# A change to a kernel

A Trainium2 kernel in raw Bass. Each change is traced through the code before it is run; then its result is given, and at the end why.

## The inputs

From the reference program:

~~~python
D_MODEL = 1024
BATCH = 1
SEQ = 256
DEPTH = 4
N_MIXERS = 3
N_MLA_LAYERS = (DEPTH + 2) // 3
N_SWA_LAYERS = (DEPTH + 1) // 3
N_FOX_LAYERS = DEPTH // 3
BLOCK = 128
NEG_INF = -1e30
RMS_EPS = 1e-6
LN_EPS = 1e-5
DEEPNORM_ALPHA = (2 * DEPTH) ** 0.25
DEEPNORM_BETA = (8 * DEPTH) ** -0.25
MLA_HEADS = 16
MLA_NOPE_DIM = 64
MLA_ROPE_DIM = 32
MLA_V_DIM = 64
MLA_Q_RANK = 384
MLA_KV_RANK = 256
ROPE_THETA = 10000.0
MLA_WIDTH = MLA_HEADS * MLA_V_DIM
MLA_IN = MLA_Q_RANK + MLA_KV_RANK + MLA_ROPE_DIM + MLA_WIDTH
SWA_Q_HEADS = 16
SWA_KV_HEADS = 4
SWA_GROUP = SWA_Q_HEADS // SWA_KV_HEADS
SWA_HEAD_DIM = 64
WINDOW = 128
SWA_WIDTH = SWA_Q_HEADS * SWA_HEAD_DIM
SWA_KV_WIDTH = SWA_KV_HEADS * SWA_HEAD_DIM
SWA_IN = 2 * SWA_WIDTH + 2 * SWA_KV_WIDTH
FOX_HEADS = 16
FOX_HEAD_DIM = 64
FOX_WIDTH = FOX_HEADS * FOX_HEAD_DIM
FOX_IN = 4 * FOX_WIDTH + FOX_HEADS
DEPTH_2 = 1
POOL_WINDOWS = (2, 4, 8, 16)
POOL_GROUPS = len(POOL_WINDOWS)
POOL_WIDTH = D_MODEL // 2
EPS = 1e-6
def setup_inputs(seed=0):
    out = dict(first_inputs(seed))
    for name, value in second_inputs(seed + 1).items():
        if name != "x":
            out[name + "_2"] = value
    return out
def setup_inputs(seed=0):
    import zlib
    import numpy as np
    out = dict(_drawn_inputs(seed))
    spreads = {}
    factors = {'mla_q_norm': 8.0,
     'mla_kv_norm': 8.0,
     'swa_sinks': 8.0,
     'b_ada_2': 4.449,
     'norm_mix_g_2': 8.0,
     'pool_scale_2': 3.227,
     'norm_ffn_g_2': 23.878,
     'norm_final_g_2': 7.813}
    for name, (base, spread) in spreads.items():
        noise = np.random.default_rng([zlib.crc32(name.encode()), seed]).standard_normal(out[name].shape)
        drawn = base * np.exp(spread * noise) if base else spread * noise
        out[name] = jnp.asarray(drawn.astype(out[name].dtype))
    for name, factor in factors.items():
        out[name] = (out[name] * factor).astype(out[name].dtype)
    return out
~~~

## The kernel

This version passes the check below. Parts that the changes do not touch are left out, as marked.

~~~python
import concourse.bass as bass
import numpy as np
from concourse import mybir
from contextlib import ExitStack
F32 = mybir.dt.float32
F32R = mybir.dt.float32r
U32 = mybir.dt.uint32
BF16 = mybir.dt.bfloat16
ALU = mybir.AluOpType
ACT = mybir.ActivationFunctionType
AX = mybir.AxisListType
P = 128
S = 256
B = S // P
D = 1024
KD = D // P
DEPTH = 4
# ... lines 18 to 21 left out
HEADS = 16
HD = 64
Q_RANK, KV_RANK, ROPE = 384, 256, 32
MLA_DK = HD + ROPE
MLA_IN = Q_RANK + KV_RANK + ROPE + D
LATENT = Q_RANK + KV_RANK
MLA_GATE = LATENT + ROPE
SWA_KV = 4
SWA_GROUP = HEADS // SWA_KV
WINDOW = 128
MOBA_HEADS = 8
AW = MOBA_HEADS * HD
# ... lines 34 to 36 left out
PEER_HEADS = 8
GT = 4
NKEYS = 128
TOPK = 16
HK = PEER_HEADS * TOPK
COLS = 512
CK = 4
# ... lines 44 to 50 left out
ADA_UNITS = 6 * D // COLS // DEPTH
# ... lines 52 to 96 left out
class Unit:
    def __init__(self, plan, kind, dst, how, ktiles=KD, cols=COLS, pieces=0, k0=0, col0=0, tiles=4, width=P, pair=None):
        self.kind, self.dst, self.how = kind, dst, how
        self.ktiles, self.cols, self.pieces, self.k0, self.col0 = ktiles, cols, pieces, k0, col0
        self.tiles, self.width = tiles, width
        self.n = len(plan)
        self.pair = self.n % PAIRS if pair is None else pair
        same = [u for u in plan if u.pair == self.pair]
        self.before = same[-1] if same else None
        last = plan[-1].count if plan else {"act": 0, "dve": 0}
        self.count = dict(last)
        self.pieces_done = (plan[-1].pieces_done if plan else 0) + pieces
# ... lines 109 to 121 left out
def build(nc, x_in, stream, table_in, bands_in, ln_in, mla_norm_in, sinks_in, wf_in, bf_in, c_in, bada_in, g2_in,
          pool_w_in, pool_scale_in, aug_in, keys_in, x_spill, mod_rows, out):
    n_chunks = stream.shape[0]
    with ExitStack() as ctx:
        def sb(name, shape, dt=F32):
            return ctx.enter_context(nc.sbuf_tensor(name, shape, dt))
        def sem(name):
            return ctx.enter_context(nc.semaphore(name))
# ... lines 130 to 150 left out
        c_col = sb("c_col", [P, KD])
        bf = sb("bf", [HEADS, 1])
        banks = ctx.enter_context(nc.psum_tensor("banks", [P, 8, COLS], F32))
# ... lines 154 to 174 left out
        mla = dict(h=cut(0, B, MLA_IN), q=cut(3392, B, HEADS * MLA_DK), kv=cut(6464, B, HEADS * 2 * HD),
                   k=cut(10560, B, HEADS * MLA_DK), qT=cut(13632, HEADS, S), kT=cut(17728, HEADS, S),
                   o=cut(10560, B, D), tmp=cut(27200, 4, HEADS, 16), g=cut(28224, LATENT))
        attn = dict(qT=cut(0, KD, S), kT=cut(2048, KD, S), v=cut(4096, B, D), gate=cut(6144, B, D),
                    o=cut(8192, B, D), aug=cut(13056, 2, S))
        aug = cut(13568, 2, S)
        forget = cut(10240, 3, S)[0:HEADS]
        ada_sum = [cut(21824, COLS), cut(32256, COLS), cut(26624, COLS)]
        moba = dict(mod=cut(0, 6, D), h=cut(6144, B, D), u=cut(8192, B, AW), q=cut(9216, B, AW), k=cut(10240, B, AW),
# ... lines 184 to 187 left out
        peer = dict(h=cut(6144, B, D), qT=cut(8192, 2 * PEER_HEADS, S), keys=cut(12288, 2 * PEER_HEADS * NKEYS),
                    scores=cut(28672, B, 2 * PEER_HEADS, NKEYS), pick=cut(22528, B, 3, HK),
# ... lines 190 to 206 left out
        def turn_units(dstT, tiles, width=P, how=COPY2, t_at=0):
            found = []
            for t0 in range(0, tiles, 4):
                n = min(4, tiles - t0)
                cuts = [(t_at + t0, t_at + t0 + min(n, 2))] + ([(t_at + t0 + 2, t_at + t0 + n)] if n > 2 else [])
                dst = [cut if dstT is None else dstT[0:width, cut[0]:cut[1]] for cut in cuts]
                found.append(Unit(plan, "turn", dst, how[:len(dst)], col0=t0, tiles=n, width=width))
            return found
        def split_turn_units(tiles, t_at=0):
            return turn_units(None, tiles, how=SPLIT2, t_at=t_at)
        def token_units(dst, width, how=COPY2, pieces=4, **k):
            return [Unit(plan, "token", [dst[:, b, c:min(c + COLS, width)] for b in range(B)], how,
                         cols=min(COLS, width - c), pieces=pieces, **k) for c in range(0, width, COLS)]
# ... lines 220 to 231 left out
        layers = []
        for l in range(DEPTH):
            kind = ("mla", "swa", "fox")[l % 3]
            L = dict(kind=kind, l=l)
            L["xT"] = split_turn_units(KD)
            if kind == "mla":
                L["w_in"] = token_units(mla["h"], MLA_IN)
                L["cT"] = split_turn_units(5)
# ... lines 240 to 252 stand in the diff
                L["f"] = [Unit(plan, "own", [forget[:, 0]], [("dve", "add_bias")])]
# ... lines 254 to 261 stand in the diff
        M = dict(kind="moba", l=DEPTH)
        M["hT"] = split_turn_units(KD)
        M["u"] = token_units(moba["u"], AW)
        M["q"] = token_units(moba["q"], AW)
        M["k"] = token_units(moba["k"], AW)
        M["v"] = token_units(moba["v"], AW)
        M["gates"] = token_units(moba["gates"], 2 * D, SIGM2)
        M["diffT"] = [Unit(plan, "own", [moba["diffT"][:, 0:2], moba["diffT"][:, 2:4]], COPY2)]
# ... lines 270 to 290 left out
        piece_landed = [sem(f"piece_landed{s}") for s in range(RAW * CK // PK)]
# ... lines 292 to 297 left out
        squares_ready, latent_ready, gate_silu = sem("squares_ready"), sem("latent_ready"), sem("gate_silu")
        q_roped, k_roped, k_built = sem("q_roped"), sem("k_roped"), sem("k_built")
        queries_turned = sem("queries_turned")
        scores_full, scores_taken, max_ready = sem("scores_full"), sem("scores_taken"), sem("max_ready")
        probs_ready, probsT_full, probsT_ready = sem("probs_ready"), sem("probsT_full"), sem("probsT_ready")
        out_full, out_taken = sem("out_full"), sem("out_taken")
        f_abs, f_exp, aug_ready = sem("f_abs"), sem("f_exp"), sem("aug_ready")
# ... lines 305 to 316 left out
        def wait_full(eng, unit):
            if unit.pieces:
                eng.wait_ge(piece_used, unit.pieces_done)
            else:
                eng.wait_ge(unit_full, unit.fulls)
        def wait_put(eng, units):
            for e in ("act", "dve"):
                counts = [part[e] for u in units for part in u.part_count if e in part]
                if counts:
                    eng.wait_ge(evac_sem[e], max(counts))
# ... lines 327 to 329 left out
        ADA_CHUNKS = ADA_UNITS * KD // CK
# ... lines 331 to 334 left out
        HALF = NKEYS // 2
        @block.sync
        def _(sp):
# ... lines 338 to 340 left out
            for L in layers:
# ... lines 342 to 347 left out
                for use, n in order:
                    for half in range(2):
# ... lines 350 to 352 left out
                        sp.dma_start(half_raw(s), stream[n][:, half * PIECE:(half + 1) * PIECE]).then_inc(piece_landed[s], 16)
# ... lines 354 to 361 left out
            with sp.Fori(at // RAW, n_chunks // RAW) as turn:
                for s in range(RAW):
                    for half in range(2):
                        sp.wait_ge(piece_lo, 2 * RAW * turn - 2 * RAW + 2 * s + half + 1 - 2 * DEPTH * ADA_CHUNKS)
                        sp.dma_start(half_raw(2 * s + half), stream[RAW * turn + s][:, half * PIECE:(half + 1) * PIECE]).then_inc(
# ... lines 367 to 372 left out
        def _(pool):
# ... lines 374 to 379 left out
            def rotate_queries(b):
# ... lines 381 to 389 left out
                pool.tensor_tensor(tmp[3], x1, sin, ALU.mult).then_inc(queries_turned, 1)
# ... lines 391 to 401 left out
            for l in range(DEPTH):
                for i in range(ADA_UNITS):
                    n = ADA_UNITS * l + i
                    if l:
                        pool.wait_ge(mod_stored, 16 * ADA_UNITS * l)
# ... lines 407 to 409 left out
                if layers[l]["kind"] == "mla":
                    pool.wait_ge(tables_loaded, 16)
                    pool.wait_ge(k_roped, l // 3 + 1)
                    wait_put(pool, layers[l]["q_up"])
# ... lines 414 to 422 left out
                for i in range(ADA_UNITS):
                    n = ADA_UNITS * l + i
                    wait_put(pool, [layers[l]["ada"][i // 2]])
# ... lines 426 to 435 left out
            pool.wait_ge(mod_stored, 16 * DEPTH * ADA_UNITS)
# ... lines 437 to 449 left out
        def _(pe):
# ... lines 451 to 458 left out
            def drop_piece(mm):
                piece[0] += 1
                mm.then_inc(piece_used, 1)
# ... lines 462 to 465 left out
            def project(unit, late=()):
                bank_free(unit)
                two = [bank_of(unit, 0), bank_of(unit, 1)]
                k = 0
                for _ in range(unit.pieces):
                    if k == KD // 2:
                        wait_put(pe, late)
                    w = take_piece()
                    for kt in range(min(PK, unit.ktiles - k)):
                        first, last = k == 0, k == unit.ktiles - 1
                        a = unit.k0 + k
                        if unit.kind == "token":
                            for b in range(B):
                                mm = parts_product(two[b][:, 0:unit.cols], [x[:, a, b * P:(b + 1) * P] for x in (xT_hi, xT_lo)],
                                                   [x[:, kt, 0:unit.cols] for x in w], first, last)
                        elif unit.kind == "feature":
                            for t in range(4):
                                mm = parts_product(two[t // 2][:, (t % 2) * S:(t % 2 + 1) * S],
                                                   [x[:, kt, t * P:(t + 1) * P] for x in w], [xT_hi[:, a], xT_lo[:, a]],
                                                   first and t % 2 == 0, last, skip_group_check=True)
                        else:
                            for t in range(2):
                                mm = parts_product(two[0][:, t * S:(t + 1) * S], [x[:, kt, t * P:(t + 1) * P] for x in w],
                                                   [xT_hi[:, a], xT_lo[:, a]], first and t == 0, last, skip_group_check=True)
                            for b in range(B):
                                mm = parts_product(two[1][:, b * 256:(b + 1) * 256],
                                                   [x[:, a, b * P:(b + 1) * P] for x in (xT_hi, xT_lo)],
                                                   [x[:, kt, 256:512] for x in w], first and b == 0, last, skip_group_check=True)
                        k += 1
                    drop_piece(mm)
            def turn(unit, src):
                bank_free(unit)
                for t in range(unit.tiles):
                    for b in range(B):
                        c = (unit.col0 + t) * unit.width
                        mm = pe.transpose(bank_of(unit, t // 2)[0:unit.width, (t % 2) * S + b * P:(t % 2) * S + (b + 1) * P],
                                          src[:, b, c:c + unit.width], ident)
                mm.then_inc(unit_full, 1)
            heads_done = [0]
            landed_place, place = [], 0
            for L in layers:
                landed_place += [place + L["chunks"] + RING // PK + n for n in range(ADA_CHUNKS)]
                place += L["chunks"] + ADA_CHUNKS + 2 * D // COLS
# ... lines 509 to 521 stand in the diff
                mm.then_inc(ada_used, 1)
            def ada_rows(l):
                pe.wait_ge(ada_summed, ADA_UNITS * (l + 1))
                pe.wait_ge(out_taken, heads_done[0])
                for i in range(ADA_UNITS):
# ... lines 527 to 550 stand in the diff
                    if g >= 1:
                        pe.wait_ge(probsT_ready, g)
                    for c in range(3):
                        mm = pe.transpose(banks[:, 6, c * P:(c + 1) * P], probs[:, g % 2, c * P:(c + 1) * P], ident)
                    mm.then_inc(probsT_full, 1)
                def outputs(h):
                    g = g0 + h
                    pe.wait_ge(probsT_ready, g + 1)
                    if g >= 1:
                        pe.wait_ge(out_taken, g)
                    o = banks[:, 7, 0:2 * HD]
                    pt = probsT[:, g % 2]
                    pe.matmul(o[:, 0:HD], pt[:, 0:P], v(h, 0), start=True, stop=True, skip_group_check=True)
                    pe.matmul(o[:, HD:2 * HD], pt[:, P:2 * P], v(h, 0), start=False, stop=False, skip_group_check=True)
# ... lines 565 to 575 stand in the diff
                    if i >= 2:
                        outputs(i - 2)
                heads_done[0] += heads
            pe.wait_ge(x_loaded, 16)
            pe.wait_ge(kept_loaded, 16)
            for L in layers:
                l = L["l"]
                for c, u in enumerate(L["xT"]):
# ... lines 584 to 587 left out
                if L["kind"] == "mla":
                    for i, u in enumerate(L["w_in"]):
                        project(u, L["xT"][1:] if i == 0 else ())
                    pe.wait_ge(latent_ready, l // 3 + 1)
                    for u in L["cT"]:
                        turn(u, mla["h"])
# ... lines 594 to 621 stand in the diff
                        project(u, L["xT"][1:] if i == 0 else ())
                    pe.wait_ge(wf_split, 1)
                    unit = L["f"][0]
                    bank_free(unit)
                    for k in range(KD):
# ... lines 627 to 638 stand in the diff
                for u in L["oT"]:
                    turn(u, o)
                wait_put(pe, L["oT"][0:1])
                for i, u in enumerate(L["out"]):
                    project(u, L["oT"][1:] if i == 0 else ())
                ada_rows(l)
            for c, u in enumerate(M["hT"]):
# ... lines 646 to 654 left out
            for g in range(PG):
                for b in range(B):
                    mm = pe.matmul(bank_of(unit, g // 2)[:, (g % 2) * S:(g % 2 + 1) * S], moba["u"][:, b, g * P:(g + 1) * P],
                                   moba["bands"][:, b, g], start=(g % 2 == 0 and b == 0), stop=(b == B - 1), skip_group_check=True)
            mm.then_inc(unit_full, 1)
# ... lines 660 to 662 left out
            for g in range(PG):
                mm = pe.matmul(bank_of(unit, g // 2)[:, (g % 2) * S:(g % 2 + 1) * S], moba["pw"][:, g], moba["diffT"][:, g],
                               start=(g % 2 == 0), stop=True, skip_group_check=True)
            mm.then_inc(unit_full, 1)
            pe.wait_ge(q_roped, 3)
            for u in M["qT"]:
                turn(u, moba["q"])
            pe.wait_ge(k_built, 3)
# ... lines 671 to 679 stand in the diff
            wait_put(pe, M["mixT"])
            for u in M["pool"]:
                project(u)
            wait_put(pe, M["oT"])
            for u in M["attn"]:
                project(u)
# ... lines 686 to 699 left out
            for j4, u in enumerate(E["scores"]):
                bank_free(u)
                for b in range(B):
                    for j in range(4):
                        mm = pe.matmul(bank_of(u, b)[:, j * P:(j + 1) * P], peer["qT"][:, 4 * j4 + j, b * P:(b + 1) * P],
                                       peer["keys"][:, (4 * j4 + j) * NKEYS:(4 * j4 + j + 1) * NKEYS], start=(j == 0), stop=True,
                                       skip_group_check=True)
                mm.then_inc(unit_full, 1)
            assert piece[0] == FIRST_U and FIRST_U % RING == 0
            def first_table(j, s):
# ... lines 710 to 712 left out
                for k in range(KD):
                    mm = parts_product(banks[:, s, 0:S], [x[:, k] for x in w], [xT_hi[:, k], xT_lo[:, k]], k == 0, k == KD - 1)
                mm.then_inc(piece_used, 1)
            def gates(m, s):
                pe.wait_ge(hot_ready, m + s + 1)
                pe.wait_ge(g_taken, m + s + 1)
                for t in range(GT):
                    for part in range(3):
                        mm = pe.matmul(banks[:, 4 + s % 2, t * HALF:(t + 1) * HALF], hot2[:, s % 2, t // 2, :, t % 2], hot1[:, s % 2, part, t // 2, :, t % 2],
                                       start=(t == 0 and part == 0), stop=(part == 2), skip_group_check=True)
                mm.then_inc(g_full, 1)
            def second_table(j, s):
                pe.wait_ge(piece_lo, FIRST_V + j + s + 1)
                pe.wait_ge(hidden_lo, j + s + 1)
                for b in range(B):
                    for d in range(D // COLS):
                        mm = parts_product(banks[:, 2 * b + d], [x[:, s, b * P:(b + 1) * P] for x in (xT_hi, xT_lo)],
                                           [x[:, s, d * COLS:(d + 1) * COLS] for x in (w_hi, w_lo)],
                                           False, False, skip_group_check=True)
                mm.then_inc(piece_used, 1)
            wait_put(pe, E["scores"])
# ... lines 734 to 737 left out
            pe.wait_ge(out_taken, heads_done[0])
            pe.wait_ge(probsT_ready, heads_done[0])
# ... lines 740 to 758 left out
        def _(act):
# ... lines 760 to 768 left out
            def split_ahead(pieces):
                while done[0] < pieces + RING:
                    if done[0] >= RING:
                        act.wait_ge(piece_used, done[0] - RING + 1)
                    earlier = sum(done[0] >= L["out"][0].pieces_done - L["out"][0].pieces + RING for L in layers)
                    split_piece(done[0] // RING * RING, done[0] % RING, earlier * ADA_LANDED // DEPTH)
                    done[0] += 1
            def evacuate(unit):
                split_ahead(unit.pieces_done - 1)
                evacuate_only(unit)
                split_ahead(unit.pieces_done)
            def evacuate_only(unit):
                for part, (engine, how) in enumerate(unit.how):
# ... lines 782 to 792 left out
                    if how == "pool_scale":
                        act.wait_ge(moba_loaded, 48)
                        for t in range(2):
                            ins = act.activation(xT_hi[:, dst[0] + t], bank_of(unit, part)[:, t * S:(t + 1) * S], ACT.Copy,
                                                 scale=moba["ps"][:, dst[0] + t:dst[0] + t + 1])
# ... lines 798 to 803 left out
                    if how == "scaled":
                        act.activation(dst, src, ACT.Copy, scale=HD ** -0.5).then_inc(evac_act, 1)
# ... lines 806 to 808 left out
            heads_done = [0]
            def attention(heads, kind, last_gate=None):
                g0 = heads_done[0]
                for i in range(heads + 1):
                    if i < heads:
                        g = g0 + i
                        act.wait_ge(max_ready, g + 1)
                        if g >= 2:
                            act.wait_ge(probsT_full, g - 1)
                        if g >= 4:
                            act.wait_ge(out_taken, g - 3)
                        if kind == "swa":
                            act.activation(sink_exp[:, g % 4], neg_max[:, g % 4], ACT.Exp, bias=sink[:, i:i + 1])
                        for b, (lo, hi) in enumerate(((0, P), (P, 3 * P))):
# ... lines 823 to 836 stand in the diff
                act.activation(small[:, 0:B], src, ACT.Sqrt, bias=small[:, eps:eps + 1], scale=scale).then_inc(dev_ready, 1)
            root = 0
            act.wait_ge(c_loaded, 16)
            act.activation(c_col[:, :], c_col[:, :], ACT.Silu).then_inc(c_silu, 1)
            act.wait_ge(eps_ready, 1)
            for L in layers:
# ... lines 843 to 846 left out
                if L["kind"] == "mla":
# ... lines 848 to 855 left out
                    act.activation(small[:, 14:16], small[:, 10:12], ACT.Sqrt, bias=small[:, 5:6],
                                   scale=1.0 / KV_RANK).then_inc(squares_ready, 1)
# ... lines 858 to 863 left out
                    ins.then_inc(gate_silu, 1)
                    act.wait_ge(k_roped, l // 3 + 1)
                    for b, u in enumerate(L["kv_up"]):
                        if b < B:
                            kh = mla["k"][:, b].rearrange("p (h d) -> p h d", d=MLA_DK)
                            ins = act.activation(kh[:, :, HD:],
                                                 mla["h"][:, b, LATENT:MLA_GATE].unsqueeze(1).broadcast_to([P, HEADS, ROPE]), ACT.Copy)
# ... lines 871 to 877 stand in the diff
                    for u in L["q"] + L["kv"] + L["gate"][:1]:
                        evacuate(u)
                    split_ahead(L["gate"][1].pieces_done - 1)
                    evacuate_only(L["gate"][1])
                else:
                    for u in L["q"]:
                        evacuate(u)
# ... lines 885 to 898 left out
            def mean_square(x):
# ... lines 900 to 904 left out
                act.activation(small[:, 0:B], small[:, 8:8 + B], ACT.Sqrt, bias=small[:, 5:6], scale=1.0 / D).then_inc(dev_ready, 1)
# ... lines 906 to 959 left out
            act.activation(small[:, 0:B], small[:, 8:8 + B], ACT.Sqrt, bias=small[:, 5:6], scale=1.0 / D).then_inc(dev_ready, 1)
        @block.vector
        def _(dve):
# ... lines 963 to 980 left out
            def split_ahead(pieces):
                while done[0] < pieces + RING:
                    split_next()
            def evacuate(unit):
                split_ahead(unit.pieces_done - 1)
                evacuate_only(unit)
                split_ahead(unit.pieces_done)
            def evacuate_only(unit):
                for part, (engine, how) in enumerate(unit.how):
# ... lines 990 to 993 left out
                    bank = bank_of(unit, part)
# ... lines 995 to 1038 left out
                    elif how == "gate1":
                        dve.wait_ge(evac_dve, unit.part_count[part]["dve"] - 1)
                        link(dve.tensor_tensor(gated[:, 0], src, moba["mod"][:, 2, unit.col0:unit.col0 + COLS], ALU.mult))
                        ins = dve.tensor_tensor(dst, dst, gated[:, 0], ALU.add)
                    ins.then_inc(evac_dve, 1)
            heads_done = [0]
            gated = s_sb[:, :, :].rearrange("p a n -> p (a n)")[:, 0:COLS].unsqueeze(1)
            def ada_unit(n):
# ... lines 1047 to 1055 stand in the diff
                        dve.wait_ge(scores_full, g0 + h - 1)
                    r = HD * (h % 2)
                    dve.tensor_scalar(attn["aug"][r:r + 48, h % 2], aug[r:r + 48, 0], const("headrow")[r:r + 48, h:h + 1], None,
                                      ALU.mult).then_inc(aug_ready, 1)
                def scale_mask(h):
                    g = g0 + h
                    if kind == "fox" and h + 1 < heads:
                        head_rows(h + 1)
                    dve.wait_ge(scores_full, g + 1)
                    if g >= 2:
                        dve.wait_ge(probs_ready, g - 1)
                    raw_scores = banks[:, 4 + g % 2, 0:384]
                    if kind == "swa":
                        slope = float(2.0 ** (-8.0 * (h + 1) / HEADS))
                        ins = dve.scalar_tensor_tensor(out=s_sb[:, g % 2], in0=const("dist"), scalar=-slope, in1=raw_scores,
                                                       op0=ALU.mult, op1=ALU.add)
                    else:
                        ins = dve.scalar_tensor_tensor(out=s_sb[:, g % 2], in0=raw_scores, scalar=scale, in1=const("causal"),
                                                       op0=ALU.mult, op1=ALU.add)
                    ins.then_inc(scores_taken, 1)
                    dve.wait_ge(scores_taken, g + 1)
                    dve.tensor_reduce(neg_max[:, g % 4, 0:1], s_sb[:, g % 2, 0:P], AX.X, ALU.max, negate=True)
                    b = dve.tensor_reduce(neg_max[:, g % 4, 1:2], s_sb[:, g % 2, P:3 * P], AX.X, ALU.max, negate=True)
                    if kind == "swa":
                        link(b)
                        b = dve.tensor_scalar(neg_max[:, g % 4], neg_max[:, g % 4], neg_sink[:, h:h + 1], None, ALU.min)
                    b.then_inc(max_ready, 1)
                def normalise(h):
# ... lines 1084 to 1090 left out
                    for b in range(B):
                        src = banks[:, 7, b * HD:(b + 1) * HD]
                        if gate is None:
                            ins = dve.tensor_scalar(o[:, b, h * HD:(h + 1) * HD], src, r[:, b:b + 1], None, ALU.mult)
                        else:
                            ins = dve.scalar_tensor_tensor(out=o[:, b, h * HD:(h + 1) * HD], in0=src, scalar=r[:, b:b + 1],
                                                           in1=gate[:, b, h * HD:(h + 1) * HD], op0=ALU.mult, op1=ALU.mult)
# ... lines 1098 to 1109 stand in the diff
                        ada_unit(ADA_UNITS * ada + i // 4 - 1)
                heads_done[0] += heads
            def rotate(x1, x2, cos, sin, tmp, last):
                note(dve.tensor_tensor(tmp[0], x1, cos, ALU.mult))
                note(dve.tensor_tensor(tmp[1], x2, sin, ALU.mult))
                note(dve.tensor_tensor(tmp[2], x2, cos, ALU.mult))
                link(dve.tensor_tensor(tmp[3], x1, sin, ALU.mult))
                note(dve.tensor_tensor(x1, tmp[0], tmp[1], ALU.subtract))
                ins = dve.tensor_tensor(x2, tmp[2], tmp[3], ALU.add)
                link(ins)
                if last is not None:
                    dve.sem_inc(last, 1)
# ... lines 1122 to 1166 left out
                dve.sem_inc(h_ready, 1)
            dve.memset(small[:, 4:5], LN_EPS)
            dve.memset(small[:, 5:6], RMS_EPS).then_inc(eps_ready, 1)
            for L in layers:
                l = L["l"]
# ... lines 1172 to 1177 stand in the diff
                    dve.wait_ge(squares_ready, l // 3 + 1)
                    dve.wait_ge(norm_loaded, 16 * (l // 3 + 1))
                    link(dve.reciprocal(small[:, 12:16], small[:, 12:16]))
                    for b in range(B):
                        for a, (lo, hi) in enumerate(((0, Q_RANK), (Q_RANK, LATENT))):
                            note(dve.scalar_tensor_tensor(out=mla["h"][:, b, lo:hi], in0=mla["h"][:, b, lo:hi],
# ... lines 1184 to 1188 left out
                    for b in range(B):
                        kr = mla["h"][:, b, LATENT:MLA_GATE]
                        rotate(kr[:, 0:16], kr[:, 16:32], const("mcos")[:, 16 * b:16 * b + 16], const("msin")[:, 16 * b:16 * b + 16],
                               [mla["tmp"][:, t, 0] for t in range(4)], None)
                    dve.sem_inc(k_roped, 1)
                    for u in L["w_in"][2:] + L["cT"] + L["q_up"]:
# ... lines 1195 to 1214 stand in the diff
                    wait_put(dve, L["f"])
                    z, t = forget[:, 0], forget[:, 1]
                    link(dve.tensor_scalar(t, z, -1.0, None, ALU.mult))
                    dve.tensor_tensor(t, t, z, ALU.max).then_inc(f_abs, 1)
                    link(dve.tensor_scalar(z, z, 0.0, None, ALU.min))
                    for u in L["k"]:
                        evacuate(u)
                    dve.wait_ge(f_exp, 1)
                    link(dve.tensor_tensor(z, z, forget[:, 2], ALU.subtract))
                    link(dve.tensor_tensor_scan(t, const("ones")[0:HEADS], z, 0.0, ALU.mult, ALU.add))
                    dve.wait_ge(aug_loaded, 16)
                    for r in (0, HD):
# ... lines 1227 to 1236 stand in the diff
            dve.wait_ge(mod_loaded, 16)
            dve.wait_ge(g2_loaded, 16)
            modulate(moba["h"], gain, moba["mod"][:, 1], moba["mod"][:, 0])
            for u in M["hT"]:
                evacuate_only(u)
            for u in M["u"] + M["q"] + M["k"] + M["v"] + M["gates"] + M["diffT"] + M["mixT"]:
                evacuate(u)
# ... lines 1244 to 1260 left out
            dve.wait_ge(probs_ready, heads_done[0])
            for u in M["attn"]:
                evacuate(u)
            wait_put(dve, M["attn"])
# ... lines 1265 to 1274 left out
            wait_put(dve, E["scores"])
# ... lines 1276 to 1284 left out
            for b in range(B):
# ... lines 1286 to 1331 left out
                dve.tensor_tensor(peer_exp[:, b], cv[:, b], cv[:, b, :, 0:1].broadcast_to(wide), ALU.subtract).then_inc(shifted_ready, 1)
# ... lines 1333 to 1348 left out
            for b in range(B):
# ... lines 1350 to 1353 left out
                dve.tensor_tensor(peer["pick"][:, b, 2].rearrange("p (h k) -> p h k", k=TOPK), peer_exp[:, b],
                                  small[:, 16 + 8 * b:24 + 8 * b].unsqueeze(2).broadcast_to(wide), ALU.mult).then_inc(pick_ready, 1)
# ... lines 1356 to 1360 left out
            def one_hot(half, m, s):
# ... lines 1362 to 1364 left out
                if half or s:
                    dve.wait_ge(hot_ready, half * HALF + m + s)
                dve.tensor_tensor(match1, keys_rep[:, half * HALF:(half + 1) * HALF].unsqueeze(1).broadcast_to(mine),
                                  picks[0].broadcast_to(mine), ALU.is_equal).then_inc(key_matched, 1)
                dve.tensor_tensor(hot2[:, s % 2], keys_rep.unsqueeze(1).broadcast_to(every), picks[1].broadcast_to(every), ALU.is_equal)
                dve.wait_ge(key_matched, half * HALF + m + s + 1)
# ... lines 1371 to 1373 left out
            def gate_hidden(half, m, s):
                dve.wait_ge(g_full, half * HALF + m + s + 1)
                mine = hidden[:, half * HALF:(half + 1) * HALF, bass.ds(GT * m + GT * s, GT)]
                dve.tensor_tensor(mine, mine, banks[:, 4 + s % 2, 0:GT * HALF].rearrange("p (t n) -> p n t", t=GT),
                                  ALU.mult).then_inc(g_taken, 1)
# ... lines 1379 to 1420 left out
            for b in range(B):
                dve.scalar_tensor_tensor(out=y_end[:, b], in0=x_end[:, b], scalar=small[:, 2 + b:3 + b], in1=final_gain,
                                         op0=ALU.mult, op1=ALU.mult).then_inc(rms_ready, 1)
# ... lines 1424 to 1447 left out
    heads = [8 * (i // 4) + 4 * f + i % 4 for i in range(8) for f in range(2)]
# ... lines 1449 to 1497 left out
~~~

## The check

Each version is built for the chip and then run in the instruction-level simulator with its race detector on. The run must end, and the outputs must be finite and agree with the reference within bounds. A version can fail by a data race, a semaphore race, a deadlock, NaN or inf, wrong values, a read of memory that it has not written, or a refusal by the build. The simulator fills memory that was never written with NaN and refuses most reads of bytes that still belong to an earlier tile. The race detector takes semaphore waits and drains, with what follows from them, as order. Queue order serves between TensorE's matmuls and transposes, except in the row-tile case below; on another engine it does not order a compute instruction's write after an earlier compute instruction's read, whatever the distance. It also counts as data races, when nothing orders them, two engines on one PSUM bank and 32-partition quadrant, reads included; two matmuls from different row tiles of one tiling mode into one bank and quadrant; and two Pool instructions in which different Q7 cores both read or both write the same 16 partitions, the cores being counted from each operand's start partition. A wait on an engine's compute instruction covers its earlier compute instructions. Most reads of SBUF or PSUM bytes last written under another tensor's name are refused, padding included.

## Change 1, to the kernel above

~~~diff
--- before.py
+++ after.py
@@ -240,13 +240,15 @@
                 L["q_up"] = token_units(mla["q"], HEADS * MLA_DK, ktiles=3, pieces=2)
                 L["kv_up"] = [Unit(plan, "token", [heads_of(b, c, c + COLS // P) for b in range(B)], HEADS2, pieces=1, ktiles=2, k0=3)
                               for c in range(0, HEADS, COLS // P)]
+                L["kT"] = turn_units(mla["kT"], HEADS, MLA_DK)
                 L["qT"] = turn_units(mla["qT"], HEADS, MLA_DK)
-                L["kT"] = turn_units(mla["kT"], HEADS, MLA_DK)
+                L["late"] = L["qT"][2:]
                 L["oT"] = split_turn_units(KD)
             elif kind == "swa":
                 L["q"] = feature_units(attn["qT"], KD, [("act", "scaled"), ("dve", "scaled")])
                 L["kv"] = [Unit(plan, "mixed", [attn["kT"][:, 0:2], attn["v"][:, :, 0:256]], COPY2, pieces=4)]
                 L["gate"] = token_units(attn["gate"], D, SILU2)
+                L["late"] = L["gate"]
                 L["oT"] = split_turn_units(KD)
             else:
                 L["q"] = feature_units(attn["qT"], KD)
@@ -254,8 +256,11 @@
                 L["k"] = feature_units(attn["kT"], KD)
                 L["v"] = token_units(attn["v"], D)
                 L["gate"] = token_units(attn["gate"], D, SILU2)
+                L["late"] = L["gate"]
                 L["oT"] = split_turn_units(KD)
             L["chunks"] = (plan[-1].pieces_done - (layers[-1]["out"][-1].pieces_done if layers else 0)) // 2
+            last = L["late"][1].pair
+            L["ada_banks"] = [2 - 2 * last, 3 - 2 * last, 2 * last]
             L["out"] = residual_units()
             L["ada"] = ada_units()
             layers.append(L)
@@ -509,13 +514,14 @@
             summed = [0]
             def ada_chunk(i):
                 n, place = summed[0], landed_place[summed[0]]
+                bank = layers[n // ADA_CHUNKS]["ada_banks"][i // (KD // CK)]
                 if n == 0:
                     pe.wait_ge(c_silu, 1)
                 for j in range(CK):
                     if j % PK == 0:
                         pe.wait_ge(piece_landed[place % RAW * 2 + j // PK], 16 * (place // RAW + 1))
                     k = i % (KD // CK) * CK + j
-                    mm = pe.matmul(banks[32 * j:32 * (j + 1), i // (KD // CK)], c_col[:, k:k + 1].broadcast_to([P, 32]),
+                    mm = pe.matmul(banks[32 * j:32 * (j + 1), bank], c_col[:, k:k + 1].broadcast_to([P, 32]),
                                    raw[:, place % RAW, j * COLS:(j + 1) * COLS], start=(k < CK), stop=(k >= KD - CK),
                                    tile_position=(0, 32 * j), skip_group_check=True)
                 summed[0] += 1
@@ -527,24 +533,27 @@
                     mm = pe.matmul(banks[:, 4 + i], const("ones")[:, 0:P], ada_sum[i], start=True, stop=True)
                     if i:
                         mm.then_inc(unit_full, 1)
-            def attention(heads, q, k, v, fox=False, ada=0, gate=()):
+            def scores(h, q, k, fox=False):
+                g = heads_done[0] + h
+                if g >= 2:
+                    pe.wait_ge(scores_taken, g - 1)
+                bank = banks[:, 4 + g % 2]
+                qh, kh = q(h), k(h)
+                if fox:
+                    pe.wait_ge(aug_ready, h + 1)
+                for cols, qb, n in (((0, P), 0, P), ((P, 3 * P), 1, 2 * P)):
+                    mm = pe.matmul(bank[:, cols[0]:cols[1]], qh[:, qb * P:(qb + 1) * P], kh[:, 0:n],
+                                   start=(qb == 0), stop=not fox, skip_group_check=True)
+                    if fox:
+                        r = HD * (h % 2)
+                        mm = pe.matmul(bank[:, cols[0]:cols[1]], attn["aug"][r:r + 48, h % 2, qb * P:(qb + 1) * P],
+                                       aug[r:r + 48, 1, 0:n], start=False, stop=True, skip_group_check=True)
+                mm.then_inc(scores_full, 1)
+            def first_scores(q, k, fox=False):
+                for h in range(2):
+                    scores(h, q, k, fox)
+            def attention(heads, q, k, v, fox=False, ada=0, late=()):
                 g0 = heads_done[0]
-                def scores(h):
-                    g = g0 + h
-                    if g >= 2:
-                        pe.wait_ge(scores_taken, g - 1)
-                    bank = banks[:, 4 + g % 2]
-                    qh, kh = q(h), k(h)
-                    if fox:
-                        pe.wait_ge(aug_ready, h + 1)
-                    for cols, qb, n in (((0, P), 0, P), ((P, 3 * P), 1, 2 * P)):
-                        mm = pe.matmul(bank[:, cols[0]:cols[1]], qh[:, qb * P:(qb + 1) * P], kh[:, 0:n],
-                                       start=(qb == 0), stop=not fox, skip_group_check=True)
-                        if fox:
-                            r = HD * (h % 2)
-                            mm = pe.matmul(bank[:, cols[0]:cols[1]], attn["aug"][r:r + 48, h % 2, qb * P:(qb + 1) * P],
-                                           aug[r:r + 48, 1, 0:n], start=False, stop=True, skip_group_check=True)
-                    mm.then_inc(scores_full, 1)
                 def turn_probs(h):
                     g = g0 + h
                     pe.wait_ge(probs_ready, g + 1)
@@ -565,11 +574,14 @@
                     pe.matmul(o[:, HD:2 * HD], pt[:, 2 * P:3 * P], v(h, 1), start=False, stop=True,
                               skip_group_check=True).then_inc(out_full, 1)
                 for i in range(heads + 2):
-                    if i < heads:
-                        scores(i)
-                    if i == 1:
-                        wait_put(pe, gate)
-                    if i % 2 == 1 and i // 2 < ada:
+                    if ada and i == 0:
+                        wait_put(pe, late[:1])
+                        ada_chunk(0)
+                    if i != 1 and max(i + 1, 2) < heads:
+                        scores(max(i + 1, 2), q, k, fox)
+                    if ada and i == 3:
+                        wait_put(pe, late)
+                    if i % 2 == 1 and 1 <= i // 2 < ada:
                         ada_chunk(i // 2)
                     if 1 <= i <= heads:
                         turn_probs(i - 1)
@@ -594,28 +606,35 @@
                     wait_put(pe, L["cT"])
                     for u in L["q_up"] + L["kv_up"]:
                         project(u)
+                    pe.wait_ge(k_built, l // 3 + 1)
+                    for u, ready in zip(L["kT"], L["kv_up"]):
+                        wait_put(pe, [ready])
+                        turn(u, mla["k"])
                     pe.wait_ge(q_roped, l // 3 + 1)
-                    for u in L["qT"]:
+                    for u in L["qT"][:2]:
                         turn(u, mla["q"])
-                    pe.wait_ge(k_built, l // 3 + 1)
-                    wait_put(pe, L["kv_up"])
-                    for u in L["kT"]:
-                        turn(u, mla["k"])
-                    wait_put(pe, L["qT"] + L["kT"])
-                    attention(HEADS, lambda h: mla["qT"][0:MLA_DK, h], lambda h: mla["kT"][0:MLA_DK, h],
-                              lambda h, b: mla["kv"][:, b, 2 * HD * h + HD:2 * HD * (h + 1)], ada=ADA_CHUNKS)
+                    wait_put(pe, L["kT"] + L["qT"][:1])
+                    queries, keys = lambda h: mla["qT"][0:MLA_DK, h], lambda h: mla["kT"][0:MLA_DK, h]
+                    first_scores(queries, keys)
+                    for u in L["qT"][2:]:
+                        turn(u, mla["q"])
+                    wait_put(pe, L["qT"][1:2])
+                    attention(HEADS, queries, keys, lambda h, b: mla["kv"][:, b, 2 * HD * h + HD:2 * HD * (h + 1)],
+                              ada=ADA_CHUNKS, late=L["late"])
                     o = mla["o"]
                 elif L["kind"] == "swa":
-                    for i, u in enumerate(L["q"] + L["kv"] + L["gate"]):
+                    for i, u in enumerate(L["q"] + L["kv"] + L["gate"][:1]):
                         project(u, L["xT"][1:] if i == 0 else ())
                     wait_put(pe, L["q"] + L["kv"])
                     def half(h):
                         return HD * (h // SWA_GROUP % 2)
-                    attention(HEADS,
-                              lambda h: attn["qT"][half(h):half(h) + HD, h // 8 * 4 + h % 4],
-                              lambda h: attn["kT"][half(h):half(h) + HD, h // 8],
-                              lambda h, b: attn["v"][:, b, HD * (h // SWA_GROUP):HD * (h // SWA_GROUP + 1)], ada=ADA_CHUNKS,
-                              gate=L["gate"])
+                    queries = lambda h: attn["qT"][half(h):half(h) + HD, h // 8 * 4 + h % 4]
+                    keys = lambda h: attn["kT"][half(h):half(h) + HD, h // 8]
+                    first_scores(queries, keys)
+                    project(L["gate"][1])
+                    attention(HEADS, queries, keys,
+                              lambda h, b: attn["v"][:, b, HD * (h // SWA_GROUP):HD * (h // SWA_GROUP + 1)],
+                              ada=ADA_CHUNKS, late=L["late"])
                     o = attn["o"]
                 else:
                     for i, u in enumerate(L["q"]):
@@ -627,12 +646,15 @@
                         mm = parts_product(bank_of(unit, 0)[0:HEADS, 0:S], [wf_hi[:, k], wf_lo[:, k]], [xT_hi[:, k], xT_lo[:, k]],
                                            k == 0, k == KD - 1)
                     mm.then_inc(unit_full, 1)
-                    for u in L["k"] + L["v"] + L["gate"]:
+                    for u in L["k"] + L["v"] + L["gate"][:1]:
                         project(u)
                     wait_put(pe, L["q"] + L["k"] + L["v"])
-                    attention(HEADS, lambda h: attn["qT"][HD * (h % 2):HD * (h % 2 + 1), h // 2],
-                              lambda h: attn["kT"][HD * (h % 2):HD * (h % 2 + 1), h // 2],
-                              lambda h, b: attn["v"][:, b, HD * h:HD * (h + 1)], fox=True, ada=ADA_CHUNKS, gate=L["gate"])
+                    queries = lambda h: attn["qT"][HD * (h % 2):HD * (h % 2 + 1), h // 2]
+                    keys = lambda h: attn["kT"][HD * (h % 2):HD * (h % 2 + 1), h // 2]
+                    first_scores(queries, keys, True)
+                    project(L["gate"][1])
+                    attention(HEADS, queries, keys, lambda h, b: attn["v"][:, b, HD * h:HD * (h + 1)], fox=True,
+                              ada=ADA_CHUNKS, late=L["late"])
                     o = attn["o"]
                 pe.wait_ge(out_taken, heads_done[0])
                 pe.wait_ge(ada_summed, ADA_UNITS * (l + 1))
@@ -671,9 +693,10 @@
             for u in M["kT"]:
                 turn(u, moba["k"])
             wait_put(pe, M["qT"] + M["kT"] + M["v"])
-            attention(MOBA_HEADS, lambda h: moba["qT"][HD * (h % 2):HD * (h % 2 + 1), h // 2],
-                      lambda h: moba["kT"][HD * (h % 2):HD * (h % 2 + 1), h // 2],
-                      lambda h, b: moba["v"][:, b, HD * h:HD * (h + 1)])
+            queries = lambda h: moba["qT"][HD * (h % 2):HD * (h % 2 + 1), h // 2]
+            keys = lambda h: moba["kT"][HD * (h % 2):HD * (h % 2 + 1), h // 2]
+            first_scores(queries, keys)
+            attention(MOBA_HEADS, queries, keys, lambda h, b: moba["v"][:, b, HD * h:HD * (h + 1)])
             pe.wait_ge(out_taken, heads_done[0])
             for u in M["oT"]:
                 turn(u, moba["o"])
@@ -823,14 +846,14 @@
                             ins = act.activation(probs[:, g % 2, lo:hi], s_sb[:, g % 2, lo:hi], ACT.Exp,
                                                  bias=neg_max[:, g % 4, b:b + 1], accum_out=row_sum[:, g % 4, b:b + 1])
                         ins.then_inc(probs_ready, 1)
-                    if i == 0 and last_gate is not None:
-                        split_ahead(last_gate.pieces_done)
                     if i >= 1:
                         g = g0 + i - 1
                         act.wait_ge(probsT_full, g + 1)
                         if g >= 2:
                             act.wait_ge(out_full, g - 1)
                         act.activation(probsT[:, g % 2], banks[:, 6, 0:384], ACT.Copy).then_inc(probsT_ready, 1)
+                    if i == 2 and last_gate is not None:
+                        split_ahead(last_gate.pieces_done)
                 heads_done[0] += heads
             def deviation(n, scale, eps, src):
                 act.wait_ge(var_ready, n)
@@ -871,7 +894,7 @@
                             if b == B - 1:
                                 ins.then_inc(k_built, 1)
                         evacuate(u)
-                    for u in L["qT"] + L["kT"]:
+                    for u in L["kT"] + L["qT"]:
                         evacuate(u)
                 elif L["kind"] == "swa":
                     act.wait_ge(fox_loaded, 48)
@@ -1047,9 +1070,10 @@
                 dve.wait_ge(ada_used, 2 * n + 2)
                 dve.wait_ge(bada_loaded, 16 * ADA_UNITS * (n // ADA_UNITS + 1))
                 t = ada_sum[n % ADA_UNITS]
-                dve.scalar_tensor_tensor(out=t, in0=banks[:, n % ADA_UNITS], scalar=1.0 / 32, in1=t, op0=ALU.mult,
+                bank = layers[n // ADA_UNITS]["ada_banks"][n % ADA_UNITS]
+                dve.scalar_tensor_tensor(out=t, in0=banks[:, bank], scalar=1.0 / 32, in1=t, op0=ALU.mult,
                                          op1=ALU.add).then_inc(ada_summed, 1)
-            def attention(heads, kind, scale, o, gate, ada=None, gate_units=()):
+            def attention(heads, kind, scale, o, gate, ada=None, between=None, gate_ready=None):
                 g0 = heads_done[0]
                 def head_rows(h):
                     if h >= 2:
@@ -1098,12 +1122,15 @@
                     ins.then_inc(out_taken, 1)
                 if kind == "fox":
                     head_rows(0)
-                for i in range(heads + 2):
+                for h in range(2):
+                    scale_mask(h)
+                if between is not None:
+                    between()
+                for i in range(2, heads + 2):
                     if i < heads:
                         scale_mask(i)
-                    if i == 0 and gate_units:
-                        split_ahead(gate_units[-1].pieces_done)
-                        wait_put(dve, gate_units)
+                    if i == 2 and gate_ready is not None:
+                        gate_ready()
                     if i >= 2:
                         normalise(i - 2)
                     if ada is not None and i % 4 == 0 and 1 <= i // 4 <= ADA_UNITS:
@@ -1172,6 +1199,8 @@
                 for u in L["xT"]:
                     evacuate_only(u)
                 split_ahead(L["xT"][-1].pieces_done)
+                def gates_landed():
+                    wait_put(dve, L["gate"])
                 if L["kind"] == "mla":
                     for u in L["w_in"][0:2]:
                         evacuate(u)
@@ -1195,20 +1224,23 @@
                         evacuate(u)
                     for u in L["kv_up"]:
                         evacuate(u)
-                    for u in L["qT"] + L["kT"]:
-                        evacuate(u)
                     if l == 0:
                         dve.wait_ge(fox_loaded, 48)
                         note(dve.tensor_scalar(neg_sink[:, :], sink[:, :], -1.0, None, ALU.mult))
                         link(dve.tensor_copy(wf_hi[:, :, :], wf[:, :, :]))
                         dve.tensor_tensor(wf_lo[:, :, :], wf[:, :, :], wf_hi[:, :, :].bitcast(F32), ALU.subtract).then_inc(wf_split, 1)
-                    dve.wait_ge(gate_silu, l // 3 + 1)
-                    attention(HEADS, "mla", float(MLA_DK ** -0.5), mla["o"], mla["h"][:, :, MLA_GATE:], l)
+                    for u in L["kT"] + L["qT"][:2]:
+                        evacuate(u)
+                    def queries_left():
+                        for u in L["qT"][2:]:
+                            evacuate(u)
+                    attention(HEADS, "mla", float(MLA_DK ** -0.5), mla["o"], mla["h"][:, :, MLA_GATE:], l, queries_left,
+                              lambda: dve.wait_ge(gate_silu, l // 3 + 1))
                 elif L["kind"] == "swa":
-                    for u in L["q"] + L["kv"]:
+                    for u in L["q"] + L["kv"] + L["gate"][:1]:
                         evacuate(u)
-                    split_ahead(L["gate"][1].pieces_done - 1)
-                    attention(HEADS, "swa", HD ** -0.5, attn["o"], attn["gate"], l, L["gate"])
+                    attention(HEADS, "swa", HD ** -0.5, attn["o"], attn["gate"], l,
+                              lambda: split_ahead(L["gate"][1].pieces_done - 1), gates_landed)
                 else:
                     for u in L["q"] + L["f"]:
                         evacuate(u)
@@ -1227,10 +1259,10 @@
                         note(dve.tensor_scalar(aug[r + 32:r + 32 + HEADS, 0], t, 8.0, None, ALU.mult))
                         note(dve.tensor_scalar(aug[r:r + HEADS, 1], t, -8.0, None, ALU.mult))
                     settle()
-                    for u in L["v"]:
+                    for u in L["v"] + L["gate"][:1]:
                         evacuate(u)
-                    split_ahead(L["gate"][1].pieces_done - 1)
-                    attention(HEADS, "fox", HD ** -0.5, attn["o"], attn["gate"], l, L["gate"])
+                    attention(HEADS, "fox", HD ** -0.5, attn["o"], attn["gate"], l,
+                              lambda: split_ahead(L["gate"][1].pieces_done - 1), gates_landed)
                 for u in L["oT"]:
                     evacuate(u)
                 layer_norm(l)
~~~

### Trace

1. Hunks in order.
- Plan: MLA `kT` is planned before `qT`, and a new `L["late"]` (two units) and `L["ada_banks"]` are added.
- `ada_chunk`: the bank comes from `ada_banks`.
- PE `scores` is hoisted, `first_scores` issues heads 0 and 1, and `attention` issues scores one head early with chunk 0 at i=0.
- PE layers: `kT` is turned per `kv_up` unit, `qT[2:]` or `gate[1]` comes after the first scores, and moba calls `first_scores`.
- ACT: `split_ahead(last_gate.pieces_done)` moves from i=0 to i=2, and the evacuation order becomes kT, qT.
- DVE: `ada_unit` uses the new bank, and `attention` takes `between` and `gate_ready`. The `split_ahead(gate_units[-1].pieces_done)` at i=0 is removed, and `gate[0]` is now passed to `evacuate`.

2. Do the plan order and the engine orders agree? PE turns kT, then qT[:2], then qT[2:]. ACT evacuates `L["kT"] + L["qT"]`. DVE evacuates `L["kT"] + L["qT"][:2]`, then qT[2:] in `queries_left`. All three follow the plan, so the cumulative counts in `wait_full` and `wait_put` keep their meaning.

3. Can kT be turned before its k is written? Unit j covers heads 4j..4j+3, and `kv_up[j]` covers the same four. `pe.wait_ge(k_built, l // 3 + 1)` covers the rope columns of both b, and `wait_put(pe, [ready])` covers the rest. `mla["o"]` overlaps k at 10560, but attention writes o only after outputs, which follow every kT turn on the in-order PE.

4. Do the MLA scores read landed queries? Heads 0 and 1 lie in qT[0], covered by `wait_put(pe, L["kT"] + L["qT"][:1])`. scores(2) at i=0 and scores(4) at i=3 need qT[0] and qT[1], covered by `L["qT"][1:2]`. scores(8) is issued at i=7, after `wait_put(pe, late)` at i=3. No gap.

5. Does each head get scores once? i=0 issues 2, i=1 skips, i=2 issues 3, i=7 issues 8, i=14 issues 15, and i=15 is past the end. scores(i+1) waits for `scores_taken` of head i-1, whose `scale_mask` needs only work issued earlier. For fox, scores(1) waits aug_ready 2, which `scale_mask(0)` supplies through `head_rows(1)` before its own `scores_full` wait. scores(2) needs aug_ready 3, which `scale_mask(1)` gives before `between`.

6. Banks of the ada sums. ADA_UNITS = 6*1024/512/4 = 3, so ADA_CHUNKS = 3*8/4 = 6. The form 2-2*last makes pairs 0 and 1 use banks 0..3. With last=1 the banks are 0, 1, 2. Chunks 0 and 1 use bank 0 (late[0]'s pair), 2 and 3 use bank 1, 4 and 5 use bank 2. Chunk 0 waits for late[:1], and the rest come after the full wait at i=3. `ada_unit` reads the same list. PE's chunk writes are ordered before `ada_unit`'s read of the bank by `ada_used`.

7. When are chunks issued? Chunk 0 at i=0, then chunk 1 at i=3, 2 at 5, 3 at 7, 4 at 9, 5 at 11. DVE asks for ada_used +2 at i=4, +4 at i=8 and +6 at i=12. These fit, provided that each chunk's weights land.

8. Do they land? `ada_chunk` waits on `piece_landed[place % RAW * 2 + j // PK]` with place = layer start + `L["chunks"] + RING // PK + n`. So the stream holds every weight piece below pd+RING first (pd = `gate[1].pieces_done`), then the six ada chunks, sharing the raw slots. Piece pd+RING-1 is half 1 of the chunk just before ada chunk 0. Its slot is reused by ada chunk RAW-1. RAW's definition is left out, but a raw slot is 4*512*4 = 8 KiB. The cuts reach 32256+512 = 32768 floats (128 KiB), and xT_hi and xT_lo take 16 KiB. Seven raw slots (56 KiB) with even two pieces of w_hi and w_lo (16 KiB) make 216 KiB, above the 208 KiB usable. So RAW-1 is among chunks 0..5.

9. Who splits piece pd+RING-1 now? `split_ahead(p)` runs `while done[0] < p + RING`, so p=pd is needed. ACT does it at i=2, where `act.wait_ge(probsT_full, g + 1)` needs only PE's i=2 turn. On DVE, swa and fox: `evacuate(gate[0])` reaches p = pd-4, and `between` is `lambda: split_ahead(L["gate"][1].pieces_done - 1)`, leaving done = pd-1+RING. The piece pd+RING-1 stays unsplit. The old i=0 call with full pieces_done is gone, and `gates_landed` holds only `wait_put(dve, L["gate"])`. The next DVE split is in `evacuate(oT[0])`, after attention. For MLA, `evacuate` of the last `kv_up` reaches p=pd, so layer 0 is safe.

10. Does sp need that split? The printed Fori loop waits on `piece_lo` before each reload of a raw half. The unrolled sp waits (350-361) and the body of `split_next` are left out. Since DVE keeps its own `done` over all pieces, its split reads raw, and reloading the half earlier would race or destroy the piece.

11. Follow layer 1 (swa) with RAW=2 as an example. PE at i=3 reaches `ada_chunk(1)` and, at j=2, waits for half 1. sp holds that half until DVE splits piece pd+RING-1. DVE passes i=2 (normalise(0), outputs(0) being issued at PE i=2), then at i=3 runs scale_mask(3) and normalise(1), which needs `outputs(1)`. That is issued at PE i=3, after the blocked chunk. PE waits on sp, sp on DVE, DVE on PE. A larger RAW up to 6 moves the block to a later chunk; chunk 5 is at i=11, still before outputs(9). DVE cannot reach `oT` in any case.

12. Remaining places. Moba has ada=0 and keeps its full wait_put. The first scores after `ada_rows` follow later evacuations on both engines. Neither adds an earlier fault. Forecast: the first swa layer should hang, on every schedule, over the DVE split one piece short. The doubt lies in the unseen sp waits and split body.

Verdict before the run: it deadlocks (chance of passing: 14 in 100).

### Result

The version deadlocked.

~~~text
DeadlockException: Deadlock detected!
simulate(): machine quiescent with 15 timeline(s) still parked — deadlock:
  Core 0: PE waits for SP, SP waits for DVE, DVE waits for PE.
  The program has branches, so an instruction said to be still to come may never run.
  Core 0: PE is stuck at I-1962 (Matmult, kernel.py:524): piece_landed1 (Sem117) is 288 and must be >= 304. SP I-197 (DMACopy, kernel.py:358) would add 16, but SP is stuck at it; 28 more instructions would add to it.
  Core 0: SP is stuck at I-197 (DMACopy, kernel.py:358): piece_lo (Sem109) is 57 and must be >= 58. DVE I-8801 (TensorTensor, kernel.py:998) would add 1, but comes 142 instructions after I-8575, where DVE is stuck; 230 more instructions would add to it.
  Core 0: DVE is stuck at I-8575 (TensorScalarPtr, kernel.py:1120): out_full (Sem145) is 17 and must be >= 18. PE I-1973 (Matmult, kernel.py:574) would add 1, but comes 9 instructions after I-1962, where PE is stuck; 54 more instructions would add to it.
  Core 0: PL is stuck at I-530 (DMACopy, kernel.py:431): evac_act (Sem122) is 44 and must be >= 50. ACT I-6729 (Activation, kernel.py:831) would add 1, but comes 76 instructions after I-6615, where ACT is stuck; 100 m
~~~

## Trying a fix

Step 9 found it: DVE stops one split short. The message's PE, SP and DVE cycle, with `piece_lo` 57 against 58, matches layer 1 under step 11's RAW=2. `gates_landed` must supply the missing `split_ahead` for swa and fox, after ACT can receive `max_ready` for head 2.

~~~diff
--- before.py
+++ after.py
@@ -1201,4 +1201,5 @@
                 split_ahead(L["xT"][-1].pieces_done)
                 def gates_landed():
+                    split_ahead(L["gate"][1].pieces_done)
                     wait_put(dve, L["gate"])
                 if L["kind"] == "mla":
~~~

DVE now splits at i=2, after `scale_mask(2)`. ACT's matching split needs PE's `turn_probs(1)` and `max_ready` of head 2, both free of this wait. PE has projected `gate[1]` before attention, so SP can refill the half for `ada_chunk(1)`. The same line serves fox. The risk is a race or count fault in layers that the hang hid, such as the new ada banks; none is visible in the printed lines. Chance of passing: 85 in 100.

The patched version passed the check.

The run confirms the missing DVE split and shows no later fault in the simulator; the patched version was not run on a chip. It cures the fault. "`gates_landed` must supply" is too strong: a call before `normalise(1)` at i=3 would likely serve. That DVE's split waits for ACT's is a guess at left-out lines.

## Why change 1 failed

The deciding rule comes from the code's waits and the message: a raw half is not reloaded before DVE has split its last piece, so that split may not wait for work behind the reload. Before the change, `split_ahead(gate_units[-1].pieces_done)` at i=0 protected these lines.

A chip would hang too: the Trainium skill's page on debugging hangs names an unsatisfiable set of semaphore waits as a cause.

The trace in hindsight. The forecast was right. Step 9 decided it, and step 11 followed the cycle to the place where the message stops. RAW=2 in step 11 was only an example; chunk 1 as the blocked chunk agrees with it. Steps 8 to 10 rested on the unprinted value of RAW and on left-out SP waits and split code. The message settles that SP waits on `piece_lo` for a split by DVE. The patched version, which supplies that split for swa and fox, passed; fox without it was never reached, and step 8's bound of RAW at six was not tested.

To carry over. When look-ahead work such as `split_ahead` is moved or trimmed around a loop, count how far each engine has advanced on entry, and check that the last item is produced before any wait that depends, through another engine, on its buffer being freed.
